# A change to a kernel

A Trainium2 kernel in Tile. Each change is traced through the code before it is run; then its result is given, and at the end why.

## The inputs

From the reference program:

~~~python
D_MODEL = 1024
BATCH = 1
SEQ = 512
DEPTH = 1
SSD_EXPAND = 2
SSD_D_INNER = SSD_EXPAND * D_MODEL
SSD_HEAD_DIM = 64
SSD_N_HEADS = SSD_D_INNER // SSD_HEAD_DIM
SSD_N_GROUPS = 4
SSD_D_STATE = 128
SSD_CONV = 4
SSD_CHUNK = 128
SSD_CONV_DIM = SSD_D_INNER + 2 * SSD_N_GROUPS * SSD_D_STATE
ATT_HEAD_DIM = 64
ATT_N_HEADS = D_MODEL // ATT_HEAD_DIM
ATT_N_KV = 4
ATT_WINDOW = 128
ATT_BLOCK = 128
ATT_SCALE = ATT_HEAD_DIM ** -0.5
ROPE_THETA = 500000.0
ROPE_DIM = ATT_HEAD_DIM // 4
MOE_N_GROUPS = 8
MOE_EXPERTS_PER_GROUP = 8
MOE_N_EXPERTS = MOE_N_GROUPS * MOE_EXPERTS_PER_GROUP
MOE_TOP_K = 2
MOE_D_FF = 256
MOE_BLOCK = 128
RMS_EPS = 1e-6
COL_Z = SSD_D_INNER
COL_XBC = SSD_CONV_DIM
COL_DT = SSD_N_HEADS
COL_Q = ATT_N_HEADS * ATT_HEAD_DIM
COL_K = ATT_N_KV * ATT_HEAD_DIM
COL_V = ATT_N_KV * ATT_HEAD_DIM
COL_GATE = D_MODEL
IN_COLS = COL_Z + COL_XBC + COL_DT + COL_Q + COL_K + COL_V + 2 * COL_GATE
DEPTH_2 = 2
N_META = 16
BLOCK_Q = 128
SB_HEADS = 16
EPS = 1e-6
def setup_inputs(seed=0):
    out = dict(first_inputs(seed))
    for name, value in second_inputs(seed + 1).items():
        if name != "x":
            out[name + "_2"] = value
    return out
def setup_inputs(seed=0):
    import zlib
    import numpy as np
    out = dict(_drawn_inputs(seed))
    spreads = {}
    factors = {'ssd_norm_g': 2.845,
     'q_norm_g': 8.0,
     'k_norm_g': 7.701,
     'sinks': 64.0,
     'b_router_group': 4.063,
     'b_router_expert': 4.328,
     'kv_norm_g_2': 2.823,
     'kv_k_norm_g_2': 6.59,
     'b_norm_g_2': 5.737,
     'b_q_norm_g_2': 5.703,
     'b_subln_g_2': 3.027}
    for name, (base, spread) in spreads.items():
        noise = np.random.default_rng([zlib.crc32(name.encode()), seed]).standard_normal(out[name].shape)
        drawn = base * np.exp(spread * noise) if base else spread * noise
        out[name] = __import__('jax').numpy.asarray(drawn.astype(out[name].dtype))
    for name, factor in factors.items():
        out[name] = (out[name] * factor).astype(out[name].dtype)
    return out
~~~

## The kernel

This version passes the check below. Parts that the changes do not touch are left out, as marked.

~~~python
# ... lines 1 to 5 stand in the diff
from concourse import mybir
F32 = mybir.dt.float32
F32R = mybir.dt.float32r
BF16 = mybir.dt.bfloat16
I32 = mybir.dt.int32
AF = mybir.ActivationFunctionType
ALU = mybir.AluOpType
AX = mybir.AxisListType
ET = mybir.EngineType
PSUM = bass.MemoryType.PSUM
DRAM = bass.MemoryType.DRAM
D = 1024
T1 = 512
T2 = 528
# ... lines 20 to 49 left out
class K:
    def __init__(self, ctx, tc, I, O):
        self.ctx, self.tc, self.nc, self.I, self.O = ctx, tc, tc.nc, I, O
        self.evac_n = 0
        self.mw, self.morder = {}, [(0, 0), (0, 1), (0, 2), (1, 0), (1, 1), (2, 0), (2, 1), (3, 0), (3, 1), (1, 2), (2, 2)] + [
            x for e in range(4, 64) for x in ((e, 0), (e, 1), (e - 1, 2))] + [(63, 2)]
        self.setup()
    def setup(self):
        tc, ctx, nc = self.tc, self.ctx, self.nc
        self.cp = ctx.enter_context(tc.tile_pool(name="cst", bufs=1))
        self.st = ctx.enter_context(tc.tile_pool(name="st", bufs=1))
        self.gp = ctx.enter_context(tc.tile_pool(name="gp", bufs=1))
        self.ps = ctx.enter_context(tc.tile_pool(name="ps", bufs=1, space=PSUM))
        self.dr = ctx.enter_context(tc.tile_pool(name="dr", bufs=1, space=DRAM))
# ... lines 64 to 71 left out
        self.xs = ExitStack()
        self.xp = self.xs.enter_context(tc.tile_pool(name="xp", bufs=1, side="right"))
# ... lines 74 to 77 left out
    NRAW, NSPL = 3, 2
    mn = 0
    def S(self, dt=F32, name="s"):
        return self.act.tile([128, self.slot], dt, tag="s", bufs=self.NS, name=name)
    def P(self, tag="m", bufs=6, name="pm"):
        return self.ps.tile([128, 512], F32, tag=tag, bufs=bufs, name=name)
    def pin(self, ins):
        return self.tc.keep_in_program_order(ins)
    @property
    def PV(self):
        k = self
        class Pinned:
            def __getattr__(self, name):
                f = getattr(k.nc.vector, name)
                return lambda *a, **kw: k.pin(f(*a, **kw))
# ... lines 93 to 99 left out
    def load(self, src, w):
        nc = self.nc
        raw = self.st.tile([128, 2112], F32, tag="raw", bufs=self.NRAW, name="raw")
        nc.sync.dma_start(raw[:, :w], src)
        return raw
    def load_split(self, src, w, K=8, raw=None, g=None):
        nc = self.nc
        raw = self.load(src, w) if raw is None else raw
        if g is not None:
            for x in (slice(0, K // 2), slice(K // 2, K)):
                r3 = raw[:, :w].rearrange("p (k c) -> p k c", k=K)[:, x]
                nc.gpsimd.tensor_tensor(r3, r3, g[:, x].unsqueeze(2).to_broadcast([128, K // 2, w // K]), op=ALU.mult)
        h = self.st.tile([128, 2112], F32R, tag="wh", bufs=self.NSPL, name="wh")
        l = self.st.tile([128, 2112], F32R, tag="wl", bufs=self.NSPL, name="wl")
        for x in (slice(0, w // 2), slice(w // 2, w)):
# ... lines 115 to 120 stand in the diff
        self.split_to(h[:, :w], l[:, :w], src, scale)
        return h, l
    def split_to(self, h, l, src, scale=None):
        nc = self.nc
        if scale is None:
            nc.scalar.activation(h, src, AF.Copy)
            nc.vector.tensor_tensor(l, src, h.bitcast(F32), op=ALU.subtract)
        else:
            nc.scalar.activation(h, src, AF.Copy, scale=scale)
            nc.vector.scalar_tensor_tensor(l, src, scale, h.bitcast(F32), op0=ALU.mult, op1=ALU.subtract)
    def mm3(self, out, ah, al, bh, bl, K=8, start=True, stop=True):
        for _ in self.mm3s(out, ah, al, bh, bl, K, K, start, stop):
            pass
    def mm3s(self, out, ah, al, bh, bl, K, step, start=True, stop=True):
        n = 3 * K
        i = 0
        for k in range(K):
            for a, b in ((ah, bh), (ah, bl), (al, bh)):
                self.mm(out, lhsT=a(k), rhs=b(k), start=start and i == 0, stop=stop and i == n - 1)
# ... lines 140 to 150 stand in the diff
            self.nc.vector.tensor_copy(out, in_)
        else:
            self.nc.scalar.activation(out, in_, AF.Copy)
    def rsqrt(self, out, ss, scale, n, name="rs", rows=128):
        nc = self.nc
        v = self.sm.tile([128, 80], F32, tag="rsv", bufs=2, name=name + "v")[0:rows, :n]
        y = self.sm.tile([128, 80], F32, tag="rsy", bufs=2, name=name + "y")[0:rows, :n]
        t = self.sm.tile([128, 80], F32, tag="rst", bufs=2, name=name + "t")[0:rows, :n]
        nc.vector.tensor_scalar(v, ss, scale, EPS, op0=ALU.mult, op1=ALU.add)
        nc.scalar.activation(y, v, AF.Ln)
        nc.scalar.activation(y, y, AF.Exp, scale=-0.5)
# ... lines 162 to 164 left out
    def bc_row(self, src, w, name):
        t = self.cp.tile([128, w], F32, name=name)
        self.nc.gpsimd.dma_start(t, bass.AP(tensor=src.tensor, offset=src.offset, ap=[[0, 128], [1, w]]))
        return t
    def small(self, src, shape, name, dt=F32):
        t = self.cp.tile(shape, dt, name=name)
        self.nc.sync.dma_start(t, src)
        return t
    def weave(self, main, fills, per_step):
        due = 0.0
        for w in main:
            due = min(due, 4.0) + (per_step if per_step is not None else w)
            while due > 0 and fills:
                c = next(fills[0], None)
                if c is None:
                    fills.pop(0)
                else:
                    due -= c
    def rest(self, fills):
        for f in fills:
            for _ in f:
                pass
# ... lines 187 to 190 left out
    def block1_body(self):
        nc, tc, I = self.nc, self.tc, self.I
# ... lines 193 to 195 left out
        for t in range(4):
            xt.append([self.S(name="xa")[:, :512] for _ in range(2)])
# ... lines 198 to 200 left out
        raw0 = [self.load(I["w_xbc"][0], 2048)]
# ... lines 202 to 218 left out
        for k in range(8):
            hh.append(self.X("hh"))
            hl.append(self.X("hl"))
            self.split_to(hh[k], hl[k], ph[k], g1[:, k:k + 1])
# ... lines 223 to 233 left out
        for name, shape in (("xbc_d", [24, 128, 512]), ("bk_d", [4, 128, 512]), ("z_d", [16, 128, 512]),
                            ("gate_d", [2, 512, 1024]), ("oT_d", [8, 128, 512])):
            setattr(self, name, self.dr.tile(shape, F32, name=name))
        self.wide = 2
        self.rest([self.dense_x(conv, 0, 4, raw0)])
        cs = self.sincos(posi)
        dq = [[self.S(name="dq") for _ in range(3)] for _ in range(4)]
        dtr = sm.tile([128, 4, 32], F32, name="dtr")
        for u in range(6):
            w = 264 if u < 4 else 256
            src = I["w_dq264"][u] if u < 4 else I["w_dq256"][u - 4]
            wh, wl = self.load_split(src, 8 * w)
            for t in range(4):
                p = self.PD()
                ts = slice(t * 128, (t + 1) * 128)
                self.mm3(p[:, :w], lambda k: hh[k][:, ts], lambda k: hl[k][:, ts], lambda k: wh[:, k], lambda k: wl[:, k])
                self.evac(dq[t][u // 2][:, (u % 2) * 256:(u % 2 + 1) * 256], p[:, :256])
# ... lines 251 to 255 left out
        fills = [self.dense_x(conv, 4, 12), self.dense_z(0, 4)]
        self.weave(self.swa(dq, qkg, snk, cs), fills, None)
        self.rest(fills)
        acc = [[None] * 2 for _ in range(4)]
        ya = [[None] * 2 for _ in range(4)]
        del hh, hl
        fills = [self.dense_z(4, 8), self.dense_g()]
        self.wide = 1
        self.weave(self.ssd(dskT, sgT, acc, ya, fills), fills, None)
        self.wide = 2
        self.rest(fills)
        x2 = [[self.S(name="x2") for _ in range(2)] for _ in range(4)]
        th = [[self.S(name="th")[:, :512] for _ in range(2)] for _ in range(4)]
# ... lines 269 to 274 left out
        N = self.norm2_prep()
# ... lines 276 to 285 left out
        step = 0
        for _ in self.ssd_out(3, self.last_norm, acc):
# ... lines 288 to 296 left out
        for n in range(4):
            wh, wl = self.load_split(I["w_out"][n], 2048)
# ... lines 299 to 322 left out
    def norm2_prep(self):
        nc, sm, I = self.nc, self.sm, self.I
        self.x2_d = self.dr.tile([512, 1024], F32, name="x2_d")
        nc.gpsimd.tensor_copy(self.ltb, self.c[:, C_LT:C_LT + 128])
        N = dict(g2=[self.S(name="g2")[:, :512] for _ in range(2)], h2={})
        for i in range(2):
            src = I["norm2_g"]
# ... lines 330 to 372 left out
        hT = []
# ... lines 374 to 406 left out
    def router(self):
        nc, pool, rt, CAP = self.nc, self.mt, self.rt, self.CAP
        lg = self.lg
        V = nc.vector
        T = lambda shape, name, dt=F32: rt.tile(shape, dt, name=name)
        K = lambda shape, name, dt=F32: pool.tile(shape, dt, name=name)
# ... lines 413 to 421 left out
        V.tensor_reduce(el, el4, axis=AX.X, op=ALU.add)
        v1, oh1, f1 = self.first_max(el, 8, "a")
        el2 = T([128, 4, 8], "el2")
        V.scalar_tensor_tensor(el2, oh1, NEG, el, op0=ALU.mult, op1=ALU.add)
        v2, oh2, f2 = self.first_max(el2, 8, "b")
        oh = T([128, 4, 8], "oh12")
        V.tensor_tensor(oh, oh1, oh2, op=ALU.add)
# ... lines 429 to 462 left out
        V.tensor_scalar(slot, rank, float(CAP), 8192.0, op0=ALU.is_ge, op1=ALU.mult)
        V.tensor_tensor(eid, eid, rank, op=ALU.add)
        V.tensor_tensor(slot, slot, eid, op=ALU.add)
# ... lines 466 to 469 left out
        V = self.PV
# ... lines 471 to 474 left out
        V.tensor_tensor(sta, cum, cnt, op=ALU.subtract)
# ... lines 476 to 482 left out
        V.tensor_reduce(pg, e, axis=AX.X, op=ALU.add)
        V.reciprocal(pg, pg)
        V.tensor_scalar(s, e2, 1.0, None, op0=ALU.add)
        V.reciprocal(s, s)
        gw = self.gw = [K([128, 4], "gw0"), K([128, 4], "gw1")]
        V.tensor_tensor(gw[0], s, pg, op=ALU.mult)
        V.tensor_tensor(gw[1], gw[0], e2, op=ALU.mult)
        ab = []
        for k in range(2):
            for t in range(4):
                A, B = [rt.tile([128, n], F32, tag="A" + x, bufs=8, name="A" + x) for x, n in (("a", CAP), ("b", 64))]
# ... lines 494 to 507 left out
        V.tensor_tensor(pos, pos, rank, op=ALU.add)
    def moe(self):
        nc, tc, I, CAP = self.nc, self.tc, self.I, self.CAP
        V = nc.vector
        pool = tc.tile_pool
        with pool(name="mt", bufs=1) as self.mt, pool(name="mr", bufs=1) as self.mr, pool(name="mp", bufs=1) as self.mp, ExitStack() as ys:
# ... lines 514 to 537 left out
            W = self.W0
            old = None
            xg = self.xgs[0]
            for e in range(64):
                g, i = divmod(e, GE)
                A = (xg[:, :, i], W)
# ... lines 544 to 550 left out
                if e < 63:
                    W = self.expert_w(e + 1)
# ... lines 553 to 598 left out
        V = self.PV
# ... lines 600 to 604 left out
        V = nc.vector
# ... lines 606 to 617 left out
    def combine_begin(self, hT):
        nc, I = self.nc, self.I
        V = nc.vector
        with self.tc.tile_pool(name="x2p", bufs=1, side="right") as xp:
            prow = self.mp.tile([128, 4, 256], F32R, tag="perm", bufs=2, name="prow").rearrange("p a b -> p (a b)").bitcast(F32)
            for k in range(2):
                pr = self.P()
                for t in range(4):
                    A = xp.tile([128, 128], F32, tag="dg", bufs=2, name="dg")
# ... lines 627 to 658 left out
    def combine(self, hT, PT):
        nc = self.nc
        V = nc.vector
        with self.tc.tile_pool(name="cb", bufs=1, side="right") as cb:
# ... lines 663 to 683 left out
    def overflow(self):
        nc, tc, I, CAP = self.nc, self.tc, self.I, self.CAP
        NB, NM = 1024 // CAP + 1, 511 // CAP + 1
        V = nc.vector
        pa, tab, ph, pq, py, po = [self.P() for _ in range(6)]
        w = self.mp.tile([128, 4, 256], F32R, tag="perm", bufs=2, name="ow").rearrange("p a b -> p (a b)").bitcast(F32)
        hid = self.mp.tile([CAP, 256], F32, tag="sg", bufs=2, name="ohid")
        hT = self.mp.tile([128, 2 * CAP], F32, tag="hT", bufs=2, name="ohT")
        xt = self.mp.tile([128, 512], F32, tag="lo", bufs=2, name="oxt")[:, :8 * CAP]
        idx = self.c[:, C_IOTA:C_IOTA + 64]
        with tc.If(self.full > CAP):
            with tc.tile_pool(name="ov", bufs=1) as ov:
# ... lines 696 to 722 left out
                for k in range(2):
# ... lines 724 to 734 left out
                    for t in range(4):
                        A = ov.tile([128, CAP], F32, tag="oA", bufs=2, name="oA")
# ... lines 737 to 745 left out
                with tc.For_i(0, n, 1) as i:
# ... lines 747 to 754 left out
                    for k, (bp, pp) in enumerate(places):
                        V.tensor_scalar(inb[k], bp, ci, None, op0=ALU.is_equal)
                        for t in range(4):
                            A = perm[t] if k == 0 else ov.tile([128, CAP], F32, tag="oA", bufs=2, name="oA")
# ... lines 759 to 789 left out
        for _ in range(n):
# ... lines 791 to 800 left out
        return pool.tile([128, 2112], F32, tag="raw", bufs=b, name="mraw")[:, :2048]
    def moe_raw(self, e, j):
        while (e, j) not in self.mw:
            self.moe_load(1)
        return self.mw.pop((e, j))
    def expert_w(self, e):
        nc = self.nc
        first = e == 0
        W = []
        for i in range(2):
            raw = self.moe_raw(e, i)
            h, l = [self.st.tile([128, 2112], F32R, tag=x, bufs=self.NSPL, name="m" + x)[:, :2048] for x in ("wh", "wl")]
            for k, c in enumerate((slice(0, 1024), slice(1024, 2048))):
# ... lines 814 to 816 left out
                eng = nc.gpsimd if first or i and (k if e == 1 else e > 2 and not k) else self.PV if e == 2 else nc.vector
# ... lines 818 to 820 left out
    def expert_m(self, A, p, i):
        xc, W = A
# ... lines 823 to 827 left out
        V = nc.vector
# ... lines 829 to 840 left out
        hT = self.mp.tile([128, 2 * CAP], F32, tag="hT", bufs=2, name="hT")
# ... lines 842 to 851 left out
        py = self.P()
# ... lines 853 to 967 left out
        self.oT = {}
# ... lines 969 to 982 left out
    def swa_scores(self, dq, qT, kT, kv, n, mask, snk):
        nc, sm = self.nc, self.sm
        k0 = 0 if n else 128
        nk = 256 - k0
        ks = slice((n - 1) * 128 + k0, (n + 1) * 128)
        qs = slice(n * 128, (n + 1) * 128)
# ... lines 989 to 1009 left out
        nm = sm.tile([128, 4], F32, tag="nm", bufs=3, name="nm")
# ... lines 1011 to 1037 left out
    def swa_values(self, dq, kv, n, w):
        nc = self.nc
        qs = slice(n * 128, (n + 1) * 128)
# ... lines 1041 to 1053 left out
    def dense_x(self, conv, u0, u1, raws=()):
# ... lines 1055 to 1064 left out
        for u in range(u0, u1):
            wh, wl = self.load_split(self.I["w_xbc"][u], 2048, raw=raws.pop(0) if raws else None)
# ... lines 1067 to 1076 left out
    def dense_z(self, u0, u1):
        nc = self.nc
        z_d = self.z_d
        for u in range(u0, u1):
            wh, wl = self.load_split(self.I["w_z"][u], 2048)
            for i in range(2):
                p = self.PD()
                cs = slice(i * 128, (i + 1) * 128)
# ... lines 1085 to 1090 left out
    def dense_g(self):
        nc = self.nc
        gate_d = self.gate_d
        for which in range(2):
            for n in range(4):
                wh, wl = self.load_split(self.I["w_gate_in"][4 * which + n], 2048)
# ... lines 1097 to 1105 left out
    def attn_out(self, ya):
# ... lines 1107 to 1119 left out
        for n in range(4):
            wh, wl = self.load_split(self.I["w_attn_out"][n], 2048)
            for t in range(4):
# ... lines 1123 to 1129 left out
                cs = slice((n % 2) * 256, (n % 2 + 1) * 256)
                nc.vector.scalar_tensor_tensor(ya[t][n // 2][:, cs], th[t][:, cs], 1.0, p[:, :256], op0=ALU.add, op1=ALU.mult)
                yield 1
    def ssd_out(self, g, st, acc):
        nc = self.nc
        yh, yl, rg = st["yh"], st["yl"], st["rg"]
        for n in range(2):
            wh, wl = self.load_split(self.I["w_ssd_out"][2 * g + n], 2048)
            wh = wh.rearrange("p (k a) c -> p k (a c)", a=2)
            wl = wl.rearrange("p (k a) c -> p k (a c)", a=2)
# ... lines 1140 to 1166 left out
    def conv_tile(self, wh, wl, i, cw):
        nc = self.nc
        p = self.PD()
        cs = slice(i * 128, (i + 1) * 128)
# ... lines 1171 to 1183 left out
    def ssd(self, dskT, sgT, acc, ya, fills):
        todo = norm = None
        G, bc = self.ssd_load(0), self.ssd_bc(0, 0)
        for g in range(4):
            for c in range(4):
                A = self.ssd_a(g, c, G)
# ... lines 1190 to 1216 left out
    def ssd_load(self, g):
        nc = self.nc
        BT, CT, Bk = self.S(name="BT"), self.S(name="CT"), self.S(name="Bk")
        xs = [self.S(name="xs") for _ in range(4)]
# ... lines 1221 to 1226 left out
    def ssd_bc(self, g, c):
        out = []
        for hf in range(2):
            out.append(self.S(name="bc")[:, :512])
            src = self.acT[8 * g + 4 * hf:8 * g + 4 * hf + 4, c * 128:(c + 1) * 128]
            self.nc.sync.dma_start(out[hf].rearrange("p (j d) -> p j d", d=128), src.partition_broadcast(128))
        return out
    def ssd_a(self, g, c, G):
# ... lines 1235 to 1239 left out
        A = {}
        p = self.P()
        for i in range(4):
            nc.tensor.transpose(p[:, i * 128:(i + 1) * 128], G["xs"][i][:, ct], self.ident)
# ... lines 1244 to 1271 left out
    def ssd_b(self, g, c, G, A, dskT):
# ... lines 1273 to 1277 left out
        py = self.P()
# ... lines 1279 to 1287 left out
        if c < 3:
            pst = self.P()
            nc.tensor.matmul(pst, lhsT=G["Bk"][:, ct], rhs=A["xde"], start=True, stop=True)
            new = self.S(name="prev")[:, :512]
# ... lines 1292 to 1297 left out
        for i in range(4):
            x = G["xs"][i][:, ct]
            nc.vector.scalar_tensor_tensor(x, x, dskT[:, 4 * g + i:4 * g + i + 1],
                                           py[:, i * 128:(i + 1) * 128], op0=ALU.mult, op1=ALU.add)
    def ssd_norm(self, g, G, sgT):
# ... lines 1303 to 1305 left out
        for i in range(4):
            y = G["xs"][i][:, :512]
            z = G["z"].pop(0)
# ... lines 1309 to 1311 left out
            if sq is None:
# ... lines 1313 to 1316 left out
            h, l = self.split(y, scale=sgT[:, ti:ti + 1])
            yh.append(h)
            yl.append(l)
        return dict(yh=yh, yl=yl, sq=sq)
    def ssd_rms(self, st):
        nc, sm = self.nc, self.sm
        sq = st.pop("sq")
# ... lines 1324 to 1329 left out
        st["rg"] = rg
# ... lines 1331 to 1336 left out
    H = ((0, 256), (256, 528))
    HX = ((16, 272), (272, 528))
    def block2_body(self, hT):
        nc, I = self.nc, self.I
# ... lines 1341 to 1344 left out
        nc.scalar.activation(ge, self.c[:, C_GE:C_GE + 128], AF.Copy)
        nc.scalar.activation(lt, self.c[:, C_LT:C_LT + 128], AF.Copy)
        self.ge, self.lt = ge, lt
        self.tc.keep_in_program_order(nc.scalar.preload_act_table_set("natural_log_exp_and_others"))
        with self.tc.tile_pool(name="la", bufs=1) as self.la:
            hT, N = self.layer_a(hT, gcol["a_norm_g"], gcol["mlp_g0"])
        N = self.mlp(hT, N, 0)
        del hT
        with self.tc.tile_pool(name="wtp", bufs=1) as self.wtp:
            hT, N = self.layer_b(N, gcol["b_norm_g"], gcol["kv_norm_g"], gcol["mlp_g1"])
        self.mlp(hT, N, 1)
    def norm_begin(self, g, d=None, cols=(0, T2)):
        return {"g": g, "d": d, "xs": ([], []), "acc": [None, None], "cols": slice(*cols)}
    def norm_tile(self, N, k, h):
        nc = self.nc
        c = N["cols"]
        if N["d"] is not None:
# ... lines 1362 to 1366 left out
        if N["acc"][x] is None:
# ... lines 1368 to 1371 left out
    def norm_split(self, N, k, h):
        c = N["cols"]
        xh, xl = self.S(F32R, name="hh"), self.S(F32R, name="hl")
        g = N["g"]
        self.split_to(xh[:, c], xl[:, c], h[:, c], None if g is None else g[:, k:k + 1])
        N["xs"][0].append(xh)
        N["xs"][1].append(xl)
    def norm_end(self, N, tiles, row=True):
        nc, sm = self.nc, self.sm
        V = nc.vector
# ... lines 1382 to 1385 left out
        if row:
            v, y, t = self.S(name="rmv"), self.S(name="rb"), self.S(name="rmt")
            for a, b in self.H:
# ... lines 1389 to 1401 left out
        for i, (a, b) in enumerate(tiles):
            nc.tensor.matmul(pc[0:b - a, i:i + 1], lhsT=acc[:, a:b], rhs=self.ones[:, 0:1], start=True, stop=True)
        full = [i for i, (a, b) in enumerate(tiles) if b - a == 128]
        V.tensor_copy(ss[:, full[0]:full[-1] + 1], pc[:, full[0]:full[-1] + 1])
        for i, (a, b) in enumerate(tiles):
            if i not in full:
                V.tensor_copy(ss[0:b - a, i:i + 1], pc[0:b - a, i:i + 1])
        self.rsqrt(rc, ss, 1.0 / D, n)
        return y, rc
    def proj_T(self, W, xs, i, spans, done):
        wh, wl = W
        xh, xl = xs
        cs = slice(i * 128, (i + 1) * 128)
        for a, b in spans:
            p = self.PD()
# ... lines 1417 to 1422 stand in the diff
        xh, xl = xs
        a, b = tile_
        p = self.PD()
        self.mm3(p[0:b - a, :256], lambda k: xh[k][:, a:b], lambda k: xl[k][:, a:b], lambda k: wh[:, k], lambda k: wl[:, k])
        done(p[0:b - a, :256])
    KB = [(0, 128), (128, 256), (256, 384), (384, 512), (512, 528)]
    def layer_a(self, hT, g, g1):
        V = self.nc.vector
        h_d = self.H_d("h_d")
        N = self.norm_begin(g, h_d)
# ... lines 1433 to 1469 stand in the diff
        self.rest([self.out_proj(self.I["a_w_o"], 6, 8, [x[0] for x in o], [x[1] for x in o], ho["h"], self.H, 0, hT, N)])
# ... lines 1471 to 1482 stand in the diff
    def H_d(self, name):
        return self.dr.tile([8, 128, 528], F32, name=name)
    def H8(self, name="hT"):
        return self.hp.tile([128, T2], F32, tag="h", bufs=8, name=name)
    def unspill(self, d, k, h):
        self.nc.sync.dma_start(h, d[k])
        return h
# ... lines 1490 to 1496 stand in the diff
                cs = slice(i * 128, (i + 1) * 128)
                for a, b in spans:
# ... lines 1499 to 1537 stand in the diff
        a, o = slice(64 * (j % 2), 64 * (j % 2) + 64), slice(64 - 64 * (j % 2), 128 - 64 * (j % 2))
        q, k = S["q"][j // 2], S["k"][j // 2]
        qs, ks = [self.la.tile([128, T2], F32R, tag="qk", bufs=7, name=x) for x in ("qs", "ks")]
# ... lines 1541 to 1570 stand in the diff
        lo = 64 * (j % 2)
        k0, k1 = self.KB[b]
        nk, n = k1 - k0, T2 - k0
        qs, ks, kl = S["qk", j]
        st = 0 if b < 2 else 256
        z, t = self.S(name="zs"), self.S(name="zt")
# ... lines 1577 to 1588 stand in the diff
                x = a + nk
            if x < e:
                V.tensor_copy(z[0:nk, x - st:e - st], p[0:nk, x - w0:e - w0])
        zz, tt = z[0:nk, pad:pad + n], t[0:nk, pad:pad + n]
# ... lines 1593 to 1604 stand in the diff
        hg, j = head
        z, sh, sl, st, pad, nk, n = S.pop(("a", j, b))
        if b == 4:
            self.R = [self.P(), self.P()]
        R = self.R
        vv = S["v"][b][0:nk, :, j]
        halves = ((0, 0, 256), (1, 256, 528)) if b < 2 else ((1, 256, 528),)
        first = {4: (1,), 1: (0,)}.get(b, ())
        last = b == 0
        for i, a, e in halves:
            for x, m in enumerate((sh, sl)):
                self.mm(R[i][:, :e - a], lhsT=self.ge[0:nk], rhs=m[0:nk, a - st:e - st],
                        start=i in first and x == 0, stop=x == 1, skip_group_check=True)
        for i, a, e in halves:
            x = max(a, self.KB[b][0])
            V.tensor_tensor(z[0:nk, x - st:e - st], z[0:nk, x - st:e - st], R[i][0:nk, x - a:e - a], op=ALU.subtract)
        zh, zl = self.S(F32R, name="zh"), self.S(F32R, name="zl")
        if pad:
# ... lines 1623 to 1631 stand in the diff
                for x, m in enumerate((sh, sl)):
                    self.mm(R[i][:, :e - a], lhsT=self.lt[0:nk], rhs=m[0:nk, a - st:e - st], start=False, stop=False, skip_group_check=True)
        def values():
            if b == 4:
                self.o = [self.P(), self.P()]
            o = self.o
            for i, a, e in halves:
                for x in (1, 0) if last else (0, 1):
# ... lines 1640 to 1651 stand in the diff
        nc, I = self.nc, self.I
        V = nc.vector
        last = layer == 1
        tl = [(16 + 128 * i, 144 + 128 * i) for i in range(4)]
        xs = N["xs"]
        spans = self.HX if last else self.H
        off = spans[0][0]
        w = spans[-1][1] - off
        N1 = None if last else self.norm_begin(None, self.H_d("h_d"))
        self.wide = 2
        for c in range(4):
            hid = ([], [])
            for u in range(4):
                W = self.load_split(I["mlp_w_in"][layer, 4 * c + u], 2048)
                for i in range(2):
                    h, l = self.S(F32R, name="vh"), self.S(F32R, name="vl")
                    hid[0].append(h)
                    hid[1].append(l)
# ... lines 1670 to 1674 left out
                    for _ in self.proj_T(W, xs, i, spans, done):
                        pass
                    self.split_to(h[:, :w], l[:, :w], r[:, :w])
                if c == 0 and u == 1:
# ... lines 1679 to 1682 left out
                    else:
# ... lines 1684 to 1686 left out
                        acc = [self.S(name="acc") for _ in range(8)]
                if last and c == 0 and u == 2:
                    acc = [[self.S(name="acc")[:, :512] for _ in range(2)] for _ in range(4)]
                    for t, (a, b) in enumerate(tl):
                        for i in range(2):
# ... lines 1692 to 1694 left out
                            self.evac(acc[t][i], p)
            if c == 3:
                del xs
            for u in range(4):
                W = self.load_split(I["mlp_w_out"][layer, 4 * c + u], 2048)
                if last:
                    for t in range(4):
# ... lines 1702 to 1704 left out
                        self.proj_tok(W, hid, (128 * t, 128 * t + 128), done)
                        if c == 3 and u % 2:
                            nc.sync.dma_start(self.O[128 * t:128 * t + 128, 512 * (u // 2):512 * (u // 2) + 512], acc[t][u // 2])
                else:
                    for i in range(2):
                        k = 2 * u + i
                        d, h = acc[k], hT[k]
                        def done(s, p):
                            x = slice(*s)
                            if c == 0:
                                self.evac(d[:, x], p)
# ... lines 1716 to 1719 left out
                        for _ in self.proj_T(W, hid, i, spans, done):
                            pass
# ... lines 1722 to 1730 left out
    def layer_b(self, N, bg, kvg, g1):
        nc, I = self.nc, self.I
        V = nc.vector
        xs, h_d = N["xs"], N["d"]
# ... lines 1735 to 1742 left out
        V.tensor_scalar(qg, qg, 0.125, None, op0=ALU.mult)
        qT = [self.H8("qT")[:, :512] for _ in range(8)]
        kT = [self.S(name="kT") for _ in range(8)]
        vt = [[None] * 2 for _ in range(5)]
        def q_half(half):
            tk = []
            return (self.qk_proj(I["b_w_q"], half, xs, self.XT[1:], tk, bg),
                    self.qk_prep(tk, self.XT[1:], half, r, qg, qT, 1, 16))
        def k_half(half, late=None):
            tk = []
            return (self.qk_proj(I["kv_w"], half, xs, self.XT, tk, kvg, late),
                    self.qk_prep(tk, self.XT, half, r, kg, kT, 0, 0))
        def both(a, b):
            for x in a:
                next(b, None)
                yield x
            yield from b
        proj, prep = k_half(0, late)
        self.rest([proj])
        proj, prep2 = q_half(0)
        self.rest([both(proj, prep), both(self.v_tok(0, xs, r, vt, kvg), prep2)])
        proj, prep = k_half(1)
        proj2, prep2 = q_half(1)
        fills = [self.v_tok(1, xs, r, vt, kvg), proj, both(proj2, prep), both(self.v_tok(2, xs, r, vt, kvg), prep2),
                 self.v_tok(3, xs, r, vt, kvg)]
        names = list(fills)
        oh, ol = [], []
        ho = []
# ... lines 1771 to 1773 left out
        def out_early():
            for k in range(8):
                ho.append(self.unspill(h_d, k, self.H8() if k < 4 else self.S(name="hS")))
            yield from self.out_proj(I["b_w_o"], 0, 4, oh, ol, ho, ((0, 256), (256, 512)), 16)
        def attn():
            todo, outs = [], []
            def step():
# ... lines 1781 to 1809 left out
        hT = [ho[k] if k < 4 else self.H8() for k in range(8)]
        self.wide = 2
        N = self.norm_begin(g1, cols=(16, T2))
# ... lines 1813 to 1815 left out
    def v_tok(self, u, xs, r, vt, g):
        V = self.nc.vector
        rc = r["c"]
        W = self.load_split(self.I["kv_w"][4 + u], 2048, g=g)
# ... lines 1820 to 1828 left out
        nc, sm, I = self.nc, self.sm, self.I
        V = nc.vector
# ... lines 1831 to 1836 left out
        V.tensor_reduce(s, pr, axis=AX.X, op=ALU.add)
# ... lines 1838 to 1840 left out
        V.tensor_scalar(lam, lam, init, None, op0=ALU.add)
# ... lines 1842 to 1844 left out
    def qk_proj(self, wsrc, half, xs, tiles, tk, g, late=None):
        for b in tiles:
            tk.append(self.S(name="tk")[:, :512])
        for u in range(2):
            W = self.load_split(wsrc[2 * half + u], 2048, g=g)
# ... lines 1850 to 1859 left out
        V = nc.vector
# ... lines 1861 to 1889 left out
    def diff_scores(self, h, i, qT, kT, lam):
        nc, sm = self.nc, self.sm
        V = nc.vector
# ... lines 1893 to 1898 left out
        nm = sm.tile([128, 2], F32, tag="dnm", bufs=3, name="dnm")
        dd = sm.tile([128, 2], F32, tag="ddd", bufs=3, name="ddd")
        ps = {}
# ... lines 1902 to 1929 left out
    def diff_T(self, h, i, w):
# ... lines 1931 to 1934 left out
        qs = slice(i * 128, (i + 1) * 128)
# ... lines 1936 to 1944 left out
        V = nc.vector
# ... lines 1946 to 1963 left out
        V.tensor_tensor(t, r, r, op=ALU.mult)
        V.scalar_tensor_tensor(t, sq, -0.5, t, op0=ALU.mult, op1=ALU.mult)
        V.scalar_tensor_tensor(r, t, 1.5, r, op0=ALU.add, op1=ALU.mult)
        V.tensor_tensor(r, o, r, op=ALU.mult)
# ... lines 1968 to 1971 left out
def units(w, width=256):
    K, N = w.shape
# ... lines 1974 to 2016 left out
    for n, src in (("a_norm_g", "a_norm_g_2"), ("kv_norm_g", "kv_norm_g_2"), ("b_norm_g", "b_norm_g_2")):
# ... lines 2018 to 2049 left out
~~~

## The check

Each version is built for the chip and then run in the instruction-level simulator with its race detector on. The run must end, and the outputs must be finite and agree with the reference within bounds. A version can fail by a data race, a semaphore race, a deadlock, NaN or inf, wrong values, a read of memory that it has not written, or a refusal by the build. The simulator fills memory that was never written with NaN and refuses most reads of bytes that still belong to an earlier tile. Tile gives a tile its slot at its first write; tiles of one tag take their slots in the order in which the code first writes them, while other ready work may be reordered; a deadlock over slots is found when the kernel is built.

## Change 1, to the kernel above

~~~diff
--- before.py
+++ after.py
@@ -1,5 +1,5 @@
 import math
-from contextlib import ExitStack
+from contextlib import ExitStack, contextmanager
 import numpy as np
 import concourse.bass as bass
 import concourse.tile as tile
@@ -115,6 +115,34 @@
             nc.scalar.activation(h[:, x], raw[:, x], AF.Copy)
             nc.vector.tensor_tensor(l[:, x], raw[:, x], h[:, x].bitcast(F32), op=ALU.subtract)
         return h[:, :w].rearrange("p (k c) -> p k c", k=K), l[:, :w].rearrange("p (k c) -> p k c", k=K)
+    def ahead(self, units):
+        self.units = units
+        self.unit = None
+        self.start_unit()
+    def start_unit(self):
+        self.unit = None
+        if self.units:
+            src, w, K = self.units.pop(0)
+            raw = self.load(src, w)
+            h = self.st.tile([128, 2112], F32R, tag="wh", bufs=self.NSPL, name="wh")
+            l = self.st.tile([128, 2112], F32R, tag="wl", bufs=self.NSPL, name="wl")
+            def pieces():
+                for i in range(0, w, w // 4):
+                    x = slice(i, i + w // 4)
+                    self.nc.scalar.activation(h[:, x], raw[:, x], AF.Copy)
+                    self.nc.vector.tensor_tensor(l[:, x], raw[:, x], h[:, x].bitcast(F32), op=ALU.subtract)
+                    yield
+            self.unit = [t[:, :w].rearrange("p (k c) -> p k c", k=K) for t in (h, l)], pieces()
+    def tick(self):
+        if self.unit is not None:
+            next(self.unit[1], None)
+    def take(self):
+        W, p = self.unit
+        for _ in p:
+            pass
+        self.start_unit()
+        return W
+    unit = None
     def split(self, src, w=T1, scale=None, eng="v"):
         nc = self.nc
         h, l = self.S(F32R, name="xh"), self.S(F32R, name="xl")
@@ -140,11 +168,23 @@
                 i += 1
             if k % step == step - 1:
                 yield
-    ppe = False
     def mm(self, *a, **kw):
-        x = self.nc.tensor.matmul(*a, **kw)
-        if self.ppe:
-            self.pin(x)
+        self.nc.tensor.matmul(*a, **kw)
+    @contextmanager
+    def in_order(self, *engines):
+        nc, pin = self.nc, self.pin
+        class Engine:
+            def __init__(self, e):
+                self.e = e
+            def __getattr__(self, name):
+                f = getattr(self.e, name)
+                return lambda *a, **kw: pin(f(*a, **kw))
+        class Core:
+            def __getattr__(self, name):
+                return Engine(getattr(nc, name)) if name in engines else getattr(nc, name)
+        self.nc = Core()
+        yield
+        self.nc = nc
     def evac(self, out, in_):
         self.evac_n += 1
         if self.evac_n % 2:
@@ -1417,6 +1457,8 @@
             for x, _ in enumerate(self.mm3s(p[:, :b - a], lambda k: wh[:, k, cs], lambda k: wl[:, k, cs], lambda k: xh[k][:, a:b], lambda k: xl[k][:, a:b], 8, 4)):
                 if x:
                     done((a, b), p[:, :b - a])
+                else:
+                    self.tick()
                 yield 0.5
     def proj_tok(self, W, xs, tile_, done):
         wh, wl = W
@@ -1433,37 +1475,49 @@
         for k in range(8):
             self.norm_tile(N, k, hT[k])
         xs = N["xs"]
-        self.o_d = self.dr.tile([8, 128, 528], F32, name="o_d")
+        self.o_d = self.dr.tile([2, 8, 128, 528], F32, name="o_d")
         r = {}
         def late():
             r["k"], r["c"] = self.norm_end(N, self.KB)
             r["q"] = self.S(name="rq")
             V.tensor_scalar(r["q"], r["k"], 0.125, None, op0=ALU.mult)
         sets = [{} for _ in range(4)]
+        W = self.I["a_w_o"]
+        self.ahead([(self.I["a_w_qkv"][i + hg], 2048, 8) for hg in range(4) for i in (0, 4, 8)] + [(W[u][:, :1536], 1536, 6) for u in range(4)]
+                   + [(W[u][:, 1536:], 512, 2) for u in range(4)])
         self.rest([self.qkv(0, xs, r, sets[0], late)])
         del hT, N
         ho = {}
         heads = [(hg, j) for hg in range(4) for j in range(4)]
-        fills = []
-        self.ppe = True
-        self.late_v = None
+        pin = self.in_order("tensor")
+        pin.__enter__()
+        fills = [self.qkv(hg, xs, r, sets[hg]) for hg in (1, 2, 3)]
+        self.late_v, self.late_a, self.o67 = [], None, []
+        o = []
+        def loads(k0, k1):
+            for k in range(k0, k1):
+                o.append(self.load_o(k))
+                yield 0.2
         for t in range(17):
             hg, j = heads[t] if t < 16 else (4, 0)
-            if j == 0:
+            if 0 < hg < 4 and j < 2:
+                while ("ready", "v")[j] not in sets[hg]:
+                    if next(fills[0], None) is None:
+                        fills.pop(0)
+            if t == 13:
                 self.rest(fills)
-                if hg < 3:
-                    fills = [self.qkv(hg + 1, xs, r, sets[hg + 1])]
-            if hg == 3 and j == 0:
                 del xs
                 r.clear()
-            if hg == 3 and j == 1:
-                fills = [self.out_early(h_d, ho)]
+                fills = [loads(0, 6), self.out_early(h_d, ho, o)]
+            if t == 12 and 0:
+                fills.insert(0, loads(0, 0))
             self.weave(self.sb_pair(sets, heads[t - 1] if t else None, heads[t] if t < 16 else None, heads[t + 1] if t < 15 else None), fills, 0.6)
-        self.late_v()
-        self.late_v = None
-        self.ppe = False
+        for f in self.late_v:
+            f()
         self.rest(fills)
-        o = [self.load_o(k) for k in (6, 7)]
+        pin.__exit__(None, None, None)
+        o = self.o67
+        self.oT = None
         hT = [self.H8() for _ in range(8)]
         self.wide = 2
         N = self.norm_begin(g1)
@@ -1471,12 +1525,14 @@
         self.wide = 0
         return hT, N
     def load_o(self, k):
-        o = self.S(name="oTr")
-        self.nc.sync.dma_start(o, self.o_d[k])
-        return self.split(o, w=528)
-    def out_early(self, h_d, ho):
-        yield 1
-        o = [self.load_o(k) for k in range(6)]
+        o = [self.S(name="oTr") for _ in range(2)]
+        for x in range(2):
+            self.nc.sync.dma_start(o[x], self.o_d[x, k])
+        return self.add_o(o, self.nc.vector)
+    def add_o(self, o, eng):
+        eng.tensor_tensor(o[0], o[0], o[1], op=ALU.add)
+        return self.split(o[0], w=528)
+    def out_early(self, h_d, ho, o):
         yield 1
         ho["h"] = [self.unspill(h_d, k, self.S(name="hS")) for k in range(8)]
         yield from self.out_proj(self.I["a_w_o"], 0, 6, [x[0] for x in o], [x[1] for x in o], ho["h"], self.H, 0)
@@ -1490,7 +1546,7 @@
     def out_proj(self, src, k0, k1, xh, xl, hT, spans, off, out=None, N=None):
         V = self.nc.vector
         for u in range(4):
-            wh, wl = self.load_split(src[u][:, 256 * k0:256 * k1], 256 * (k1 - k0), k1 - k0)
+            wh, wl = self.take() if self.unit is not None else self.load_split(src[u][:, 256 * k0:256 * k1], 256 * (k1 - k0), k1 - k0)
             for i in range(2):
                 h = hT[2 * u + i]
                 d = (out or hT)[2 * u + i]
@@ -1499,39 +1555,42 @@
                     p = self.PD()[:, :b - a]
                     for x, _ in enumerate(self.mm3s(p, lambda k: wh[:, k, cs], lambda k: wl[:, k, cs], lambda k: xh[k][:, a:b], lambda k: xl[k][:, a:b], k1 - k0, (k1 - k0) // 2)):
                         if not x:
+                            self.tick()
                             yield 0.0625 * (k1 - k0)
                     V.tensor_tensor(d[:, a + off:b + off], p, h[:, a + off:b + off], op=ALU.add)
                     if b == spans[-1][1] and N is not None:
                         self.norm_tile(N, 2 * u + i, d)
                     yield 0.0625 * (k1 - k0)
     def qkv(self, hg, xs, r, out, late=None):
-        V = self.nc.vector
         for nm, base in (("q", 0), ("k", 4)):
-            W = self.load_split(self.I["a_w_qkv"][base + hg], 2048)
+            W = self.take()
             out[nm] = []
             for i in range(2):
                 t = self.H8(nm + "T")
                 out[nm].append(t)
                 def done(s, p):
                     if r:
-                        V.tensor_tensor(t[:, s[0]:s[1]], p, r[nm][:, s[0]:s[1]], op=ALU.mult)
+                        self.nc.vector.tensor_tensor(t[:, s[0]:s[1]], p, r[nm][:, s[0]:s[1]], op=ALU.mult)
                     else:
                         self.evac(t[:, s[0]:s[1]], p)
                 yield from self.proj_T(W, xs, i, self.H, done)
             if not r:
                 late()
                 for t in out[nm]:
-                    V.tensor_tensor(t, t, r[nm], op=ALU.mult)
+                    self.nc.vector.tensor_tensor(t, t, r[nm], op=ALU.mult)
         out["ready"] = True
-        W = self.load_split(self.I["a_w_qkv"][8 + hg], 2048)
-        out["v"] = [self.S(F32R, name="v")[:, :512].rearrange("p (h x d) -> p x h d", h=4, x=2) for _ in self.KB]
+        W = self.take()
+        v = [self.S(F32R, name="v")[:, :512].rearrange("p (h x d) -> p x h d", h=4, x=2) for _ in self.KB]
         rc = r["c"]
         for b, tl in enumerate(self.KB):
             n = tl[1] - tl[0]
             def done(p):
-                h, l = [out["v"][b][0:n, x] for x in range(2)]
+                h, l = [v[b][0:n, x] for x in range(2)]
                 self.split_to(h, l, p.rearrange("p (h d) -> p h d", h=4), rc[0:n, b:b + 1])
             self.proj_tok(W, xs, tl, done)
+            self.tick()
+            if b == 4:
+                out["v"] = v
             yield 1
     def sb_split(self, S, j):
         nc = self.nc
@@ -1541,30 +1600,45 @@
         if j % 2 == 0:
             S["kl"] = self.la.tile([128, T2], F32R, tag="qk", bufs=7, name="kl")
         kl = S["kl"]
+        S["qk", j] = qs, ks, kl
         nc.scalar.activation(qs[a], q[a], AF.Copy)
         nc.gpsimd.tensor_tensor(qs[o], q[a], qs[a].bitcast(F32), op=ALU.subtract)
+        yield
         nc.scalar.activation(ks[a], k[a], AF.Copy)
         nc.scalar.activation(ks[o], k[a], AF.Copy)
         nc.gpsimd.tensor_tensor(kl[a], k[a], ks[a].bitcast(F32), op=ALU.subtract)
-        S["qk", j] = qs, ks, kl
     def sb_pair(self, sets, old, new, nxt):
         if new is not None and ("qk", new[1]) not in sets[new[0]]:
-            self.sb_split(sets[new[0]], new[1])
+            for _ in self.sb_split(sets[new[0]], new[1]):
+                pass
+        more = iter(())
         for b in (4, 3, 2, 1, 0):
-            v = None
+            v = a = None
             if old is not None:
                 v = self.sb_b(sets[old[0]], old, b)
                 next(v)
             if new is not None:
-                self.sb_a(sets[new[0]], new[1], b)
-            if b == 2 and nxt is not None and "ready" in sets[nxt[0]]:
-                self.sb_split(sets[nxt[0]], nxt[1])
+                a = self.sb_a(sets[new[0]], new[1], b)
+                next(a)
+            if self.late_a is not None:
+                next(self.late_a, None)
+            if v is not None:
+                next(v)
+            if a is not None:
+                next(a)
+            self.late_a = a
+            if v is not None:
+                next(v)
+            if b == 3 and nxt is not None and "ready" in sets[nxt[0]]:
+                more = self.sb_split(sets[nxt[0]], nxt[1])
+            next(more, None)
             yield 1
-            if self.late_v is not None:
-                self.late_v()
-                self.late_v = None
+            if len(self.late_v) > 1:
+                self.late_v.pop(0)()
             if v is not None:
-                self.late_v = next(v)
+                self.late_v.append(next(v))
+        for _ in more:
+            pass
     def sb_a(self, S, j, b):
         nc = self.nc
         V = nc.vector
@@ -1577,12 +1651,20 @@
         sh, sl = self.S(F32R, name="sph"), self.S(F32R, name="spl")
         pad = k0 - st
         mask = self.c[0:nk, C_SBM:C_SBM + nk]
+        ps = []
         spans = [(k0, 256), (256, 528)] if b < 2 else [(k0, 528)]
         for a, e in spans:
             w0 = a if b == 4 else max(st if a < 256 else 256, min(a, e - 256))
             p = self.P()
             self.mm(p[0:nk, :e - w0], lhsT=ks[:, k0:k1], rhs=qs[:, w0:e], start=True, stop=False)
             self.mm(p[0:nk, :e - w0], lhsT=kl[lo:lo + 64, k0:k1], rhs=qs[lo:lo + 64, w0:e], start=False, stop=True)
+            ps.append((p, a, e, w0))
+        S["a", j, b] = (z, sh, sl, st, pad, nk, n)
+        if pad:
+            nc.gpsimd.memset(sh[0:nk, 0:pad].bitcast(F32), 0.0)
+            nc.gpsimd.memset(sl[0:nk, 0:pad].bitcast(F32), 0.0)
+        yield
+        for p, a, e, w0 in ps:
             x = a
             if a == k0:
                 V.tensor_tensor(z[0:nk, a - st:a - st + nk], p[0:nk, a - w0:a - w0 + nk], mask, op=ALU.add)
@@ -1593,12 +1675,9 @@
         V.tensor_scalar(tt, zz, 40.0, None, op0=ALU.min)
         nc.scalar.activation(tt, tt, AF.Exp)
         nc.scalar.activation(tt, tt, AF.Ln, bias=1.0)
+        yield
         V.tensor_tensor(tt, tt, zz, op=ALU.max)
-        if pad:
-            nc.gpsimd.memset(sh[0:nk, 0:pad].bitcast(F32), 0.0)
-            nc.gpsimd.memset(sl[0:nk, 0:pad].bitcast(F32), 0.0)
         self.split_to(sh[0:nk, pad:pad + n], sl[0:nk, pad:pad + n], tt)
-        S["a", j, b] = (z, sh, sl, st, pad, nk, n)
     def sb_b(self, S, head, b):
         nc = self.nc
         V = nc.vector
@@ -1623,9 +1702,11 @@
             nc.gpsimd.memset(zh[0:nk, 0:pad].bitcast(F32), 0.0)
             nc.gpsimd.memset(zl[0:nk, 0:pad].bitcast(F32), 0.0)
         zc = slice(pad, pad + n)
+        yield
         nc.scalar.activation(z[0:nk, zc], z[0:nk, zc], AF.Exp)
+        yield
         nc.scalar.activation(zh[0:nk, zc], z[0:nk, zc], AF.Copy)
-        nc.gpsimd.tensor_tensor(zl[0:nk, zc], z[0:nk, zc], zh[0:nk, zc].bitcast(F32), op=ALU.subtract)
+        (V if hg == 3 and j == 3 else nc.gpsimd).tensor_tensor(zl[0:nk, zc], z[0:nk, zc], zh[0:nk, zc].bitcast(F32), op=ALU.subtract)
         yield
         if not last:
             for i, a, e in halves:
@@ -1640,12 +1721,22 @@
                     self.mm(o[i][0:64 if x else 128, :e - a], lhsT=vv[:, 0] if x else vv, rhs=(zh, zl)[x][0:nk, a - st:e - st],
                             start=i in first and not x, stop=last and not x, skip_group_check=True)
             if last:
+                h = 4 * hg + j
+                if h > 11:
+                    r = slice(64 * (h % 2), 64 * (h % 2) + 64)
+                    if h % 2 == 0:
+                        self.oT = [self.S(name="oT") for _ in range(2)]
+                    for i, (a, e) in enumerate(self.H):
+                        for x in range(2):
+                            self.evac(self.oT[x][r, a:e], o[i][64 * x:64 * x + 64, :e - a])
+                    if h % 2:
+                        self.o67.append(self.add_o(self.oT, V))
+                    return
                 oT = self.S(name="oT")
                 for i, (a, e) in enumerate(self.H):
-                    nc.scalar.activation(oT[0:64, a:e], o[i][64:128, :e - a], AF.Copy)
-                    V.tensor_tensor(oT[0:64, a:e], o[i][0:64, :e - a], oT[0:64, a:e], op=ALU.add)
-                h = 4 * hg + j
-                nc.sync.dma_start(self.o_d[h // 2, 64 * (h % 2):64 * (h % 2) + 64], oT[0:64])
+                    self.evac(oT[:, a:e], o[i][:, :e - a])
+                for x in range(2):
+                    nc.sync.dma_start(self.o_d[x, h // 2, 64 * (h % 2):64 * (h % 2) + 64], oT[64 * x:64 * x + 64])
                 self.o = None
         yield values
     def mlp(self, hT, N, layer):
~~~

### Trace

1. Inventory, in diff order.
- `ahead`/`start_unit`/`tick`/`take`: weights are loaded one unit early into tags `raw`, `wh`, `wl`, split in quarters.
- `mm`, `in_order`: tensor pinning through a proxy `self.nc`.
- `proj_T`: a `tick` per half.
- `layer_a`: `o_d` becomes [2, 8, 128, 528]. The unit list, new fills, `late_v` as a list, `late_a`, `o67` and `loads(0, 6)` from t = 13 are added.
- `load_o`/`add_o`/`out_early`: two halves are loaded and summed.
- `out_proj`, `qkv`: `take`, and `out["v"]` is published last.
- `sb_split`, `sb_pair`, `sb_a`, `sb_b`: cut into more stages.
- `values`: heads 12 to 15 stay in SBUF `oT`; the others go to `o_d[x, h // 2, ...]`.

2. Does the unit list match its takers? `qkv(hg)` takes three units, at bases 0, 4 and 8, for four groups: 12. `out_early` takes four of w=1536, K=6; the last `out_proj` takes four of w=512, K=2. Columns `[:, :1536]` equal 256·0 to 256·6, and `[:, 1536:]` equal 256·6 to 256·8. Total 20, all taken in order. After the last, `self.unit = None`, so later `out_proj` calls use `load_split`. Quarters of 2048, 1536 and 512 divide evenly, and `take` drains every remaining piece, so a unit is complete before its matmuls. Closed.

3. Does the proxy lose anything? `Core.__getattr__` returns real engines except tensor. `pin(f(...))` is what the old `self.pin(x)` did. `self.nc = nc` is restored by `pin.__exit__`, which resumes the generator after its `yield`; its StopIteration is the normal end for a context manager.

4. Do the generator stages line up? `sb_b` stops at: after the `ge` matmuls and subtraction; after `Exp`; after `zh`/`zl`; then at `yield values`. `sb_pair` calls `next(v)` three times before its own yield and once after, in `append(next(v))`. That matches. `sb_a` stops after the matmuls, after `Ln`, and ends after the split. Its third part runs as `late_a` one step later. For head j, b=0, it runs in the next pair's b=4 step, while `sb_b` reads that head's b=0 halves only in the b=0 step. At t=16, b=4, the last `late_a` finishes. Every `sph`/`spl` has its writer traced before its reader.

5. PSUM tag `m`, 6 buffers: `R` 2, `o` 2, scores at most 2 (`spans` for b < 2). The scores are read by `next(a)` in the same step. Six fit. `self.o` is no longer cleared for h > 11, but the next b=4 replaces it. Whether the last pair staying referenced matters to slot release is not shown by any printed line.

6. Heads 12 to 15. Head 12 writes rows 0:64 of both `oT` tiles and head 13 rows 64:128; `self.H` covers 0:256 and 256:528. `add_o` therefore reads complete 528-column tiles, the width `unspill` and the old `load_o` already used. Heads 14 and 15 do the same. `o67` gets two entries, the last from the drain `for f in self.late_v: f()`. GpSimd does not touch PSUM there. Legal and covered.

7. When are heads 0 to 11 stored to `o_d`? The store is inside `values` for b=0. The queue rule is `if len(self.late_v) > 1: self.late_v.pop(0)()`, then an append, both after `yield 1`. By hand, t=1: b=4 appends, giving [4]; b=3 finds length 1 and appends, giving [4,3]; b=2 runs 4, leaving [3,2]; b=1 runs 3, leaving [2,1]; b=0 runs 2, leaving [1,0]. Then t=2: after the b=4 yield it runs 1; after the b=3 yield it runs head 0's b=0. So head h is stored after the b=3 yield of t = h+2. Middle trip: head 5 at t=7. Head 11 is stored after the b=3 yield of t=13.

8. When does `loads(0, 6)` read? It is installed at t == 13, and `weave` runs it during each yield with per step 0.6, each load costing 0.2.
- b=4 yield: due 0.6, then about 0.4, 0.2 and -5.6e-17. Loads k = 0, 1, 2.
- b=3 yield: due about 0.6. Loads k = 3, 4, 5; before the third, due is still about 0.2, so rounding cannot postpone it.

The fills run while `sb_pair` is suspended at `yield 1`, so they precede the `pop(0)()` of that step.

9. What does k=5 read? `self.nc.sync.dma_start(o[x], self.o_d[x, 5])` reads all 128 rows. Rows 0:64 are head 10, stored in t=12. Rows 64:128 are head 11 (`h // 2` = 5, `h % 2` = 1; 11 > 11 is false, so it goes to `o_d`). Its store is traced after this read. Could another line have written those rows? `o_d` is a fresh DRAM tile in `layer_a`, and its only printed writer is that `dma_start`. Could Tile reorder the store ahead? Dependencies follow the traced order: a read followed by a write of the same bytes becomes write-after-read, which keeps the store behind the load.

10. Did the old order have this? The old `late_v` ran head 11's b=0 after the b=4 yield of t=13. The old `out_early` spent its first `yield 1` there and loaded only in the b=3 yield. The extra lag of one step removed exactly that margin. k=4 (heads 8 and 9) is unaffected.

11. Consequence: o[0] and o[1] for k=5 hold never-written bytes in rows 64:128. `add_o` sums them, `split` feeds the `a_w_o` matmuls, and every column of `h` would be touched.

12. Remaining: `sets[hg]` readiness. Before t=4, 8 and 12 the `while` loop forces "ready", and at j=1 it forces "v". Head (hg,0)'s `values` first runs at t = 4hg+1 or later, and `sb_b` reads `S["v"]` at t = 4hg+1, after the force. Closed. The NS slot count is left out, so no deadlock claim is possible.

13. Weighing: slot pressure is undecidable from the printed lines. The early read of `o_d[x, 5, 64:128]` is certain on every schedule and is not a race, because it is ordered read first. Forecast: a read of DRAM never written, whose NaN fill would then spread to the output.

Verdict before the run: it reads memory that it has not written, or goes out of bounds (chance of passing: 5 in 100).

### Result

The version produced NaN or inf.

~~~text
NonfiniteError: o_d_15121 has 33792 nan elements, 50%
~~~

## Trying a fix

Steps 7 to 9 found this fault: load k = 5 precedes head 11's store. In `o_d`, 64 rows of 528 columns give the message's 33792 elements, half of a 128-row slice. A repair can move that load beyond the b=3 yield; its step cost does so without changing `late_v`.

~~~diff
--- before.py
+++ after.py
@@ -1498,5 +1498,5 @@
             for k in range(k0, k1):
                 o.append(self.load_o(k))
-                yield 0.2
+                yield 0.3
         for t in range(17):
             hg, j = heads[t] if t < 16 else (4, 0)
~~~

At 0.3 per load and 0.6 per step, two loads run at each yield: 0 and 1 at b=4, 2 and 3 at b=3, 4 and 5 at b=2. Head 11 is stored between the last two yields. The constant 0.6 is exactly twice 0.3 in floating point, so no third load slips in. `out_early` reaches its `unspill` loads one step later, at b=0. That shift could upset the unprinted `NS` slots or expose a hidden fault, but adds no tile. Chance of passing: 79 in 100.

The patched version passed the check.

The pass shows that load k = 5 no longer reads rows that were never written; by the code, loads k = 4 and 5 are issued in the b=2 yield, after head 11's store. The patched version was not run on a chip. Moving that load was not the only possible repair: tracing head 11's store before the b=3 yield would also put it first (not run). The patch cures the fault. Its side effect is that `out_early` reaches its `unspill` loads one step later. The order still rests on 0.3 against 0.6, not on a guard; splitting off the k = 5 load after the b=3 yield would leave the earlier loads' timing alone (not run).

## Why change 1 failed

A load sees only the stores that the code issues before it: Tile builds its dependencies in that order, so a load traced ahead of the store is ordered first and never waits for it. The NaN fill is stated in the check's description. Before the change, the store was traced between the b=4 and b=3 yields, and the first load in the b=3 yield.

A chip would be harmed too: the load would fetch whatever DRAM held (not run).

The trace in hindsight. The forecast named the right fault; the check reports it as NaN rather than as a read of unwritten memory. Steps 7 to 9 decided it: the queue traced by hand and the weave arithmetic place the load of k=5 ahead of head 11's store. Step 10 recounts correctly why the older order was safe.

The message confirms step 11's rows by count; the spread to the output that steps 11 and 13 expect is not run, since the report stops at `o_d`. Step 12's open slot question, where NS is left out, and step 5's doubt over `self.o` did not turn into faults: the patched version leaves those lines alone, adds no tile, and builds and passes. No second fault showed.

To carry over. When a change delays deferred stores to DRAM, or brings the loads of an interleaved fill forward, list for each load the step in which its last writer is traced, and compare it with the step in which the fill issues that load. Where the two steps are the same, as here, see which comes first: the fill runs during the yield, and the store is traced after it.
